# A change to a kernel

A Trainium2 kernel in raw Bass. Each change is traced through the code before it is run; then its result is given, and at the end why.

## The inputs

From the reference program:

~~~python
D_MODEL = 1024
BATCH = 1
SEQ = 128
DEPTH = 2
DEC_BATCH = 1
DEC_SEQ = 512
PAST_LEN = 128
GRID_W = 64
N_EVEN = (DEPTH + 1) // 2
N_ODD = DEPTH // 2
EPS = 1e-6
Q_BLOCK = 128
ROPE_BASE = 10000.0
B_HEADS = 8
B_KV_HEADS = 2
B_HEAD_DIM = 64
A_HEADS = 4
A_QK_DIM = 64
A_V_DIM = 128
A_CHUNK = 64
EVEN_IN = B_HEADS * B_HEAD_DIM + 2 * B_KV_HEADS * B_HEAD_DIM + A_HEADS * (2 * A_QK_DIM + 2 * A_V_DIM) + 4 * A_HEADS
EVEN_MIX = B_HEADS * B_HEAD_DIM + A_HEADS * A_V_DIM
C_HEADS = 8
C_Q_LORA = 384
C_KV_LORA = 256
C_NOPE = 64
C_ROPE = 32
C_V = 64
D_RNN = 512
RG_BLOCKS = 8
RG_BW = D_RNN // RG_BLOCKS
RG_C = 8.0
CONV_W = 4
CONV_LEFT = 2
ODD_IN = C_Q_LORA + C_KV_LORA + C_ROPE + 2 * D_RNN
ODD_MIX = C_HEADS * C_V + D_RNN
N_EXPERTS = 16
EXPERT_FF = 512
EC_CAPACITY = 2
kernel_name = 'hybrid_diffusion_prefix_step'
~~~

The reference program's inputs, by name, type and shape:

~~~text
x_prompt: float32 [1, 128, 1024]
x_sample: float32 [1, 512, 1024]
state_mlstm_C: float32 [1, 1, 2, 4, 64, 128]
state_mlstm_n: float32 [1, 1, 2, 4, 64]
state_mlstm_m: float32 [1, 1, 2, 4]
cache_gqa_k: float32 [1, 1, 128, 2, 64]
cache_gqa_v: float32 [1, 1, 128, 2, 64]
cache_mla_ckv: float32 [1, 1, 128, 256]
cache_mla_krope: float32 [1, 1, 128, 32]
state_rglru_h: float32 [1, 1, 2, 512]
c: float32 [1, 1024]
c_ctx: float32 [1024]
norm1_w: float32 [2, 1024]
norm2_w: float32 [2, 1024]
final_norm_w: float32 [1024]
ada_w: float32 [2, 1024, 6144]
ada_b: float32 [2, 6144]
ev_w_in: float32 [1, 1024, 2320]
ev_w_out: float32 [1, 1024, 1024]
gqa_q_norm: float32 [1, 64]
gqa_k_norm: float32 [1, 64]
mlstm_gate_b: float32 [1, 16]
mlstm_norm_w: float32 [1, 512]
od_w_in: float32 [1, 1024, 1696]
od_w_out: float32 [1, 1024, 1024]
mla_q_norm: float32 [1, 384]
mla_kv_norm: float32 [1, 256]
mla_w_uq: float32 [1, 384, 768]
mla_w_ukv: float32 [1, 256, 1024]
rg_conv_w: float32 [1, 4, 512]
rg_conv_b: float32 [1, 512]
rg_wa: float32 [1, 2, 8, 64, 64]
rg_ba: float32 [1, 2, 512]
rg_wx: float32 [1, 2, 8, 64, 64]
rg_bx: float32 [1, 2, 512]
rg_lambda: float32 [1, 2, 512]
router_w: float32 [2, 1024, 16]
exp_w_gate: float32 [2, 16, 1024, 512]
exp_w_up: float32 [2, 16, 1024, 512]
exp_w_down: float32 [2, 16, 512, 1024]
~~~

## The kernel

This version passes the check below. Parts that the changes do not touch are left out, as marked.

~~~python
import itertools
import math
from contextlib import ExitStack
import concourse.bass as bass
from concourse import mybir
F32 = mybir.dt.float32
F32R = mybir.dt.float32r
U32 = mybir.dt.uint32
I32 = mybir.dt.int32
BF16 = mybir.dt.bfloat16
ALU = mybir.AluOpType
ACT = mybir.ActivationFunctionType
AX = mybir.AxisListType
P = 128
D = 1024
KD = D // P
NS, NP = 512, 128
NT = NS + NP
TILES = NT // P
ST = NS // P
PT = ST
# ... lines 22 to 38 left out
CAPS, CAPP = NS * 2 // NE, NP * 2 // NE
CAP = CAPS + CAPP
FB = FF // P
class Steps:
    def __init__(self, eng, sem):
        self.eng, self.sem, self.n = eng, sem, 0
    def __call__(self, ins):
        self.n += 1
        ins.then_inc(self.sem, 1)
        return self.n
    def wait(self):
        self.eng.wait_ge(self.sem, self.n)
# ... lines 51 to 53 left out
class Carve:
    def __init__(self, ap, at=0):
        self.ap, self.at = ap, at
    def __call__(self, *dims):
        n = 1
        for d in dims:
            n *= d
        assert self.at + n <= self.ap.shape[1], (self.at, n, self.ap.shape)
        a = self.ap[:, self.at:self.at + n]
        self.at += n
        if len(dims) == 1:
            return a
        names = "abcde"[:len(dims)]
        spec = "p (" + " ".join(names) + ") -> p " + " ".join(names)
        return a.rearrange(spec, **{k: v for k, v in zip(names[1:], dims[1:])})
def build(nc, A, O):
    ctx = ExitStack()
    with ctx:
        place = {}
        def sb(name, shape, dt=F32):
            t = ctx.enter_context(nc.sbuf_tensor(name, shape, dt))
            place[name] = nc.sbuf_base - 4 * math.prod(shape[1:])
            return t
        def rounded(name, words):
            return nc.alloc_sbuf_tensor_at(name + "_rounded", [P, words], F32R, offset=place[name])[:, :]
        in_use = []
# ... lines 80 to 88 stand in the diff
        x_rows = dram("x_rows", [NT, D])
        xm_rows = dram("xm_rows", [NT, D])
        mod_rows = dram("mod_rows", [2, 2, 6 * D])
        shift_rows = dram("shift_rows", [2, 2, NE])
        ring = sb("ring", [P, 6, 4096])
        xT = sb("xT", [P, KD, NT])
        xr = sb("xr", [P, TILES, D])
        proj = sb("proj", [P, TILES, PROJ_W])
        ident = sb("ident", [P, P])
        small = sb("small", [P, 640])
        hold = sb("hold", [P, 2, D])
        psum = ctx.enter_context(nc.psum_tensor("psum", [P, 8, 512], F32))
        def bank(n, w=512):
            return psum[:, n, 0:w]
# ... lines 103 to 106 left out
        ringf = ring[:, :, :].rearrange("p a b -> p (a b)")
# ... lines 108 to 110 left out
        GRP = 4
        CHUNKS = [(l, j) for l in range(2) for j in range(3)]
# ... lines 113 to 120 left out
        def piece_source(c, k):
            l, j = CHUNKS[c]
            return A["ada_w"][l, k * P:(k + 1) * P, j * 2048:(j + 1) * 2048]
        def piece_product(pe, c, k, buf, banks):
            for g in range(GRP):
                mm = pe.matmul(psum[32 * g:32 * g + 2, banks[c % 2], :], cT[:, k::KD], buf[:, g * 512:(g + 1) * 512],
                               start=(k == 0), stop=(k == KD - 1))
            return mm
        def load_bias(sp, c, loaded):
            l, j = CHUNKS[c]
            for g in range(GRP):
                at = j * 2048 + g * 512
                sp.dma_start(modrow[32 * g:32 * g + 2, c % 2, :], A["ada_b"][l:l + 1, at:at + 512].to_broadcast([2, 512])).then_inc(loaded, 16)
        def chunk_rows(dve, own, c, banks):
            for g in range(GRP):
                q = slice(32 * g, 32 * g + 2)
                own(dve.tensor_tensor(modrow[q, c % 2, :], psum[q, banks[c % 2], :], modrow[q, c % 2, :], ALU.add))
            own.wait()
        def store_chunk(sp, c, stored):
            l, j = CHUNKS[c]
            for g in range(GRP):
                at = j * 2048 + g * 512
                sp.dma_start(mod_rows[l, :, at:at + 512], modrow[32 * g:32 * g + 2, c % 2, :]).then_inc(stored, 16)
# ... lines 144 to 194 left out
        assert R2.at + 64 + 128 <= 4 * 4096
# ... lines 196 to 200 left out
        def front():
            s = {n: sem("f0_" + n) for n in ("consts", "cin", "silu", "fixed", "ada", "row_act", "row_dve", "modT", "modcol", "recip", "diag", "tmp", "tmpa", "xhigh",
                                             "gb", "ssq", "root", "own", "mown", "turned", "mm", "act", "dve",
                                             "used", "rows", "stored0", "stored1", "bias0", "bias1", "xlow", "whigh", "wlow", "zero", "m0", "tabs", "late", "ones",
                                             "gT", "gL", "gB", "rhs", "e8", "S", "mp", "gM", "gE", "decw", "cT", "cols", "pick", "bits",
                                             "sq", "hsum", "hroot", "normed", "kcache", "rot", "roped", "group", "g_act", "g_dve", "half", "out", "aown", "down")}
            s_p = [sem(f"f0_p{i}") for i in range(NMOD)]
# ... lines 208 to 214 stand in the diff
            ROWS = 5 * KD
            MODT = (7, 0, 1, 6)
            ssq, rstd = small[:, 0:TILES], small[:, 8:8 + TILES]
# ... lines 218 to 227 left out
            plan = [("rows", 0), ("xs", 0), ("modcols", 0), ("turn", 0), ("split", 0), ("xs", 1), ("apply", 0), ("turn", 1), ("unit", 0), ("xs", 2), ("apply", 1),
                    ("turn", 2), ("unit", 1), ("xs", 3), ("apply", 2), ("turn", 3), ("unit", 2), ("evict", 0), ("xs", 4), ("apply", 3), ("turn", 4), ("unit", 3),
                    ("evict", 1), ("apply", 4), ("evict", 2), ("split", 1)]
            left = list(range(len(pieces)))
            for n in range(3, N):
                i, t = divmod(n, TILES)
                if n > 3:
                    plan.append(("unit", n))
                plan.append(("evict", n))
                if i in (1, 2, 3) and t == 2:
                    plan.append(("split", i + 1))
                if (i, t) in ((1, 0), (1, 4), (2, 0), (2, 1)):
                    plan.append(("gate", {(1, 0): 1, (1, 4): 2, (2, 0): 3, (2, 1): 4}[i, t]))
                m = n - 2 * TILES
                if 0 <= m < TILES + 3:
                    for what, tile in (("norm_c", m - 2), ("norm_b", m - 1), ("norm_a", m)):
                        if 0 <= tile < TILES:
# ... lines 245 to 254 stand in the diff
            def copied_by(g, who):
                return sum(group_copies(i)[who] for i in range(g + 1))
# ... lines 257 to 262 left out
            with nc.Block("front") as block:
                @block.sync
                def _(sp):
                    def weight(i):
                        sp.wait_ge(s["mm"], TILES * (i - 1))
                        sp.dma_start(weights[i][0], weights[i][3]).then_inc(w_in[i], 16)
                    def rope_tables():
                        sp.wait_ge(s["xlow"], TILES)
                        for dst, src in [(tabs, A["rope_b"]), (wqk[:, 0, :], A["gqa_q_norm"].to_broadcast([P, BD])),
                                         (wqk[:, 1, :], A["gqa_k_norm"].to_broadcast([P, BD])), (gtab, A["gate_tab"]), (selpair, A["selpair"]),
                                         (kc, A["cache_gqa_k"][0, 0].rearrange("s h d -> s (h d)"))]:
# ... lines 274 to 284 left out
                    sp.dma_start(c_rows[0:KD, :], A["c"].rearrange("a (k p) -> (a k) p", p=P)).then_inc(s["consts"], 16)
                    sp.dma_start(c_rows[KD:2 * KD, :], A["c_ctx"].rearrange("(k p) -> k p", p=P)).then_inc(s["consts"], 16)
                    sp.dma_start(c_rows[2 * KD:3 * KD, :], A["norm1_w"][0].rearrange("(k p) -> k p", p=P)).then_inc(s["consts"], 16)
                    sp.dma_start(c_rows[3 * KD:5 * KD, :], A["ada_b"][0, 0:2 * D].rearrange("(k p) -> k p", p=P)).then_inc(s["consts"], 16)
                    sp.dma_start(ident[:, :], A["ident"]).then_inc(s["consts"], 16)
                    for k in range(KD):
                        sp.dma_start(first_buf[k], piece_source(0, k)).then_inc(s_ada[k], 16)
                    for t in range(TILES):
                        sp.dma_start(xr[:, t, :], A["x_sample"][0, t * P:(t + 1) * P, :] if t < ST else A["x_prompt"][0]).then_inc(x_in[t], 16)
                        if t in (0, 4):
                            sp.dma_start(weights[t // 4][0], weights[t // 4][3]).then_inc(w_in[t // 4], 16)
                    sp.dma_start(gate_b, A["mlstm_gate_b"].to_broadcast([P, 16])).then_inc(s["gb"], 16)
                    sp.wait_ge(s["zero"], 1)
                    with nc.allow_non_contiguous_dma(reason="8 words"):
                        sp.dma_start(S8[0:8, 0:1], A["state_mlstm_m"][0, 0].rearrange("d (h e) -> (d h) e", e=1)).then_inc(s["m0"], 16)
                    stored = [0, 0]
                    load_bias(sp, pieces[0][0], s[f"bias{pieces[0][0] % 2}"])
                    for p, (c, k) in enumerate(pieces):
                        if p % KD == 6 and p + KD < len(pieces):
# ... lines 304 to 312 stand in the diff
                        else:
                            sp.wait_ge(s["ada"], 1)
                        sp.dma_start(mod_buf[p % NMOD], piece_source(c, k)).then_inc(s_p[p % NMOD], 16)
                        if p % KD == 3 and p > KD:
                            sp.wait_ge(s["rows"], p // KD)
                            store_chunk(sp, c - 1, s[f"stored{(c - 1) % 2}"])
                            stored[(c - 1) % 2] += GRP
                    c = pieces[-1][0]
                    late_loads()
                    sp.wait_ge(s["rows"], len(pieces) // KD)
                    store_chunk(sp, c, s[f"stored{c % 2}"])
                    stored[c % 2] += GRP
                    sp.wait_ge(s["kcache"], 1)
                    sp.dma_start(O[5][0, 0].rearrange("s h d -> s (h d)"), proj[:, PT, C_KB:C_KB + P]).then_inc(s["out"], 16)
                    sp.dma_start(O[6][0, 0].rearrange("s h d -> s (h d)"), proj[:, PT, C_VB:C_VB + P]).then_inc(s["out"], 16)
                    for i in range(2):
                        sp.wait_ge(s[f"stored{i}"], 16 * stored[i])
# ... lines 330 to 332 left out
                def _(pe):
# ... lines 334 to 369 left out
                    def piece(n):
# ... lines 371 to 375 left out
                        if k == 0 and n >= 2 * KD:
                            pe.wait_ge(s["rows"], n // KD - 1)
                        piece_product(pe, c, k, mod_buf[n % NMOD], (6, 7)).then_inc(s["used"], 1)
# ... lines 379 to 445 left out
                def _(act):
                    own = Steps(act, s["aown"])
                    def root(t):
# ... lines 449 to 451 left out
                        act.activation(rstd[:, t:t + 1], ssq[:, t:t + 1], ACT.Sqrt, scale=1.0 / D, bias=EPS).then_inc(s["root"], 1)
# ... lines 453 to 476 left out
                    def gate(step):
                        if step == 1:
# ... lines 479 to 481 left out
                            act.activation(g_b[0:GR], g_b[0:GR], ACT.Ln, bias=1.0).then_inc(s["gB"], 1)
                        elif step == 3:
                            act.wait_ge(s["gM"], 2)
                            act.activation(g_w1[0:GR], g_m[0:GR], ACT.Exp, scale=-1.0, bias=mp52[0:GR]).then_inc(s["gE"], 1)
                            act.activation(g_en[0:GR], g_en[0:GR], ACT.Exp, scale=-1.0).then_inc(s["gE"], 1)
                            act.activation(g_wk[0:GR], g_a[0:GR], ACT.Exp, bias=nme[0:GR]).then_inc(s["gE"], 1)
# ... lines 488 to 499 left out
                    for what, n in plan:
# ... lines 501 to 526 left out
                        elif what == "norm_a":
# ... lines 528 to 533 left out
                            act.activation(hroot[:, 10 * n:10 * n + 10], hsum[:, 10 * n:10 * n + 10], ACT.Sqrt, scale=1.0 / BD, bias=EPS).then_inc(s["hroot"], 1)
# ... lines 535 to 537 left out
                def _(dve):
                    own = Steps(dve, s["own"])
# ... lines 540 to 550 left out
                    def modcols():
# ... lines 552 to 560 left out
                        dve.sem_inc(s["modcol"], 1)
# ... lines 562 to 616 left out
                            dve.sem_inc(s["S"], 1)
# ... lines 618 to 714 left out
                            dve.sem_inc(s["rows"], 1)
# ... lines 716 to 737 left out
        def mlstm():
# ... lines 739 to 763 left out
            with nc.Block("mlstm") as block:
# ... lines 765 to 878 left out
                def _(act):
# ... lines 880 to 909 left out
                    for i in range(TILES):
                        if i + 1 < TILES:
                            exponent(i + 1, 0)
                        if i == TILES - 1:
                            act.wait_ge(s["sq"], i)
                            act.activation(rs[:, 0:4 * i], ssq[:, 0:4 * i], ACT.Sqrt, scale=1.0 / AV, bias=EPS).then_inc(s["root"], 1)
# ... lines 916 to 920 left out
                    act.activation(rs[:, 4 * TILES - 4:4 * TILES], ssq[:, 4 * TILES - 4:4 * TILES], ACT.Sqrt, scale=1.0 / AV, bias=EPS).then_inc(s["last_root"], 1)
                    for n, t in enumerate(order):
                        act.wait_ge(s["turned"], n + 1)
                        act.activation(xT[:, 4:8, t * P:(t + 1) * P], bank(n % 4).rearrange("p (k c) -> p k c", k=4), ACT.Copy).then_inc(s["copied"], 1)
                @block.vector
                def _(dve):
                    own = Steps(dve, s["own"])
# ... lines 928 to 1021 left out
        def attention(name, heads, scale, q_of, k_of, v_of, slots, tmp, extra=None, short=0):
            s = {n: sem(f"{name}_{n}") for n in ("s", "max", "p", "sum", "n", "na", "t", "c0", "c1", "o", "out", "own", "halves")}
            extra = extra or {}
            NB = 5
            four = tmp(4, NT)
            Pb = [four[:, n, :] for n in range(4)] + [xm[:, 1, 0:NT]]
            mx, nb, rsum, rr = (small[:, 300 + 8 * i:300 + 8 * i + NB] for i in range(4))
            units = [(h, t) for h in range(heads) for t in range(TILES)]
            wide = [t < ST for _, t in units]
# ... lines 1031 to 1037 stand in the diff
                return psum[:, b:b + 2, 0:HALF] if wide[u] else psum[:, b, short:short + P]
            def rows(u):
                return Pb[u % NB].rearrange("p (a n) -> p a n", a=2) if wide[u] else Pb[u % NB][:, 0:P]
# ... lines 1041 to 1050 left out
            with nc.Block(name) as block:
                @block.sync
                def _(sp):
                    if "sync" in extra:
                        extra["sync"](sp, s["p"])
                @block.tensor
                def _(pe):
                    def turn(u):
                        h, t = units[u]
                        wait_rows(pe, u)
                        if u >= 1:
# ... lines 1062 to 1067 stand in the diff
                    def values(pair, j, c):
                        if j == 0 and c == 0:
                            pe.wait_ge(s["c0"], TILES * (2 * pair + 2))
                            pe.wait_ge(s["c1"], ST * (2 * pair + 2))
                            if pair >= 1:
                                pe.wait_ge(s["out"], 2 * pair)
                        part = slice(c * 256, (c + 1) * 256)
# ... lines 1075 to 1083 stand in the diff
                        if i < N:
                            h, t = units[i]
                            b = 2 * (i % 2)
                            if i >= 2:
                                pe.wait_ge(s["p"], i - 1)
                            if "gpsimd" in extra and t == 0 and h >= 4:
                                pe.wait_ge(s["halves"], 2 * (h - 3))
                            parts = k_of(h, t)
                            for a in range(2 if wide[i] else 1):
                                w = slice(a * HALF, (a + 1) * HALF) if wide[i] else slice(0, short + P)
# ... lines 1094 to 1096 left out
                        if i >= NB - 1:
                            u = i - NB + 1
                            turn(u)
# ... lines 1100 to 1105 stand in the diff
                def _(dve):
                    if "vector" in extra:
                        extra["vector"](dve)
# ... lines 1109 to 1116 stand in the diff
                            own.link(dve.tensor_reduce(mx[:, i % NB:i % NB + 1], scores(i), AX.XY if wide[i] else AX.X, ALU.max))
                            if i >= NB:
                                dve.wait_ge(s["p"], i - NB + 1)
# ... lines 1120 to 1126 left out
                        if i >= NB - 1:
# ... lines 1128 to 1130 left out
                            if t == 0 and h >= NSL:
                                dve.wait_ge(s["o"], (h - NSL) // 2 + 1)
                            if wide[u]:
                                dve.tensor_copy(slots[h % NSL][:, 0:3, t * P:(t + 1) * P], psum[:, 4, 0:3 * P].rearrange("p (b c) -> p b c", c=P)).then_inc(s["c0"], 1)
                            else:
                                if h >= 4:
                                    dve.wait_ge(s["o"], (h - 4) // 2 + 1)
# ... lines 1138 to 1143 stand in the diff
                @block.scalar
                def _(act):
                    if "scalar" in extra:
                        extra["scalar"](act)
                    for i in range(N + NB - 1):
                        if i >= NB - 1 and wide[i - NB + 1]:
# ... lines 1150 to 1152 left out
                            if t == 0 and h >= NSL:
                                act.wait_ge(s["o"], (h - NSL) // 2 + 1)
                            act.activation(slots[h % NSL][:, 3:TILES, t * P:(t + 1) * P], psum[:, 5, 0:2 * P].rearrange("p (b c) -> p b c", c=P), ACT.Copy).then_inc(s["c1"], 1)
                        if i < N:
# ... lines 1157 to 1159 left out
                            act.activation(rows(i), scores(i), ACT.Exp, bias=nb[:, i % NB:i % NB + 1], scale=scale,
# ... lines 1161 to 1171 left out
                def _(pool):
                    if "gpsimd" in extra:
                        halves = Steps(pool, s["halves"])
                    for u in range(N):
                        if "gpsimd" in extra and u % TILES == 0 and u // TILES < 4:
                            if u:
                                pool.wait_ge(s["n"], u - (u + TILES - 4) // TILES)
                            extra["gpsimd"](pool, halves, u // TILES)
# ... lines 1180 to 1182 left out
                        w = NT if wide[u] else P
                        pool.tensor_scalar(Pb[u % NB][:, 0:w], Pb[u % NB][:, 0:w], rr[:, u % NB:u % NB + 1], None, ALU.mult).then_inc(s["n"], 1)
        idx = sb("idx", [CAP, NE], I32)
        gate = sb("gate", [CAP, NE])
        wv = ringf[:, 0:2 * 4096].rearrange("p (k n) -> p k n", k=KD)
# ... lines 1188 to 1190 left out
        def out_splits(l, s):
            def scalar_end(act):
                act.wait_ge(s["w"], 16)
                for k in SPLIT_FIRST[l]:
                    act.activation(wv_high[:, k, :], wv[:, k, :], ACT.Copy).then_inc(s["high"], 1)
            def vector_end(dve):
                for n, k in enumerate(SPLIT_FIRST[l]):
# ... lines 1198 to 1217 stand in the diff
            return issue
        EXPERT_W = ("exp_w_gate", "exp_w_up", "exp_w_down")
        EXPERT_ORDER = [(0, 0), (1, 0)]
        for e in range(1, NE):
            EXPERT_ORDER += [(0, e), (1, e), (2, e - 1)]
        EXPERT_ORDER.append((2, NE - 1))
        PLACE_OF = {w: m for m, w in enumerate(EXPERT_ORDER)}
# ... lines 1225 to 1231 stand in the diff
        AT_ONCE = 4
        LAST_SLOTS = (2, 3, 7, 8)
        wraw = [nc.alloc_sbuf_tensor_at(f"wraw{i}", [P, 4096], F32, offset=place[n] + 4 * at) for i, (n, at) in enumerate(SLOT_AT)]
        PARTS = 4
        SLOT_OF = [m % NSLOT for m in range(3 * NE - 4)] + list(LAST_SLOTS)
        FREED_BY = [max([x for x in range(m) if SLOT_OF[x] == SLOT_OF[m]], default=None) for m in range(3 * NE)]
        def load_piece(sp, l, m, i, ready):
            n, e = EXPERT_ORDER[m]
            w = 4096 // PARTS
            if n == 2:
                piece = A[EXPERT_W[n]][l, e].rearrange("(f p) n -> f p n", p=P)[i]
            else:
                piece = A[EXPERT_W[n]][l, e].rearrange("(p k) n -> p (k n)", p=P)[:, i * w:(i + 1) * w]
            sp.dma_start(wraw[SLOT_OF[m]][:, i * w:(i + 1) * w], piece).then_inc(ready[SLOT_OF[m]], 16)
# ... lines 1246 to 1250 left out
        def expert_semaphores(l):
            return [sem(f"x{l}_w{i}") for i in range(NSLOT)]
# ... lines 1253 to 1256 left out
        def out_and_route(l, early, ready, following, x_in, final_w=None):
            s = {n: sem(f"o{l}_{n}") for n in ("mods", "mm", "gx", "x", "sq", "root", "own", "xm", "turned", "copied",
# ... lines 1259 to 1323 left out
            ROWS, AT, ROUNDS = (B0 + NE, NE), (0, CAPS), (CAPS // 8, CAPP // 8)
# ... lines 1325 to 1328 left out
            def choose(dve, own, c):
                a, rows = aff[c], ROWS[c]
# ... lines 1331 to 1337 left out
            def root(act, t):
# ... lines 1339 to 1341 left out
                act.activation(rstd[:, t:t + 1], ssq[:, t:t + 1], ACT.Sqrt, scale=1.0 / D, bias=EPS).then_inc(s["root"], 1)
# ... lines 1343 to 1383 left out
            def scalar_prompts(act):
                act.wait_ge(s["x"], 2 * TILES)
                act.dma_start(x_rows[PT * P:(PT + 1) * P, :], xr[:, PT, :]).then_inc(s["stp"], 16)
# ... lines 1387 to 1389 left out
                act.wait_ge(s[f"row{PT % 2}"], 16 * (PT // 2))
                act.activation(xm[:, PT % 2, :], xr[:, PT, :], ACT.Copy, scale=rstd[:, PT:TILES]).then_inc(s["xm"], 1)
# ... lines 1392 to 1394 left out
                act.dma_start(xm_rows[PT * P:(PT + 1) * P, :], xm[:, PT % 2, :]).then_inc(s["rowp"], 16)
            def vector_choice(dve, own):
# ... lines 1397 to 1401 left out
                dve.sem_inc(s["top"], 1)
            def vector_chosen(dve):
                dve.wait_ge(s["it"], 4)
                dve.tensor_scalar(pick_p, spread[:, CAPS:CAPS + 2 * CAPP], token_of[:, PT:TILES], rstd[:, PT:TILES], ALU.is_equal, ALU.mult).then_inc(s["pick"], 1)
# ... lines 1406 to 1422 left out
            with nc.Block(f"out_{l}") as block:
                @block.sync
                def _(sp):
# ... lines 1426 to 1429 left out
                    sp.dma_start(mrows[4 * KD:5 * KD, :], A["norm2_w"][l].rearrange("(k p) -> k p", p=P)).then_inc(s["mrow"], 16)
                    sp.dma_start(mrows[5 * KD:5 * KD + TILES, :], A["token_ids"].rearrange("a (t p) -> (a t) p", p=P)).then_inc(s["mrow"], 16)
                    with nc.allow_non_contiguous_dma(reason="64-byte rows"):
                        sp.dma_start(rw, A["router_w"][l].rearrange("(k p) e -> p k e", p=P)).then_inc(s["mods"], 16)
# ... lines 1434 to 1436 left out
                        sp.dma_start(chan[:, 4, :], A["norm2_w"][l].rearrange("(p k) -> p k", p=P)).then_inc(s["mods"], 16)
# ... lines 1438 to 1458 left out
                def _(pe):
                    def step(u, k, first, last):
# ... lines 1461 to 1466 left out
                    def product(t, h):
# ... lines 1468 to 1472 left out
                        for at, k in enumerate(K_ORDER):
                            if u == 0 and k in split_later:
                                pe.wait_ge(s["wlow"], split_later.index(k) + 1)
                            elif u == 0:
                                pe.wait_ge(early["low"], at + 1)
# ... lines 1478 to 1540 left out
                    own = Steps(dve, s["own"])
# ... lines 1542 to 1663 left out
        def last_result(pe, t, b):
            for h in range(2):
                part = slice(h * 512, (h + 1) * 512)
# ... lines 1667 to 1669 left out
        def experts(l, ready, routed, following, x_in, final_w=None):
# ... lines 1671 to 1739 left out
            def tensor(pe):
# ... lines 1741 to 1792 left out
                def into_hidden(e, h):
# ... lines 1794 to 1801 left out
                    for k in range(4 * h, 4 * h + 4):
                        rows = xgT[:, e % 2, k, :]
# ... lines 1804 to 1816 left out
                def down(e):
# ... lines 1818 to 1826 left out
                    for f in range(FB):
                        pair = [wraw[SLOT_OF[m]][:, f * D + c * 512:f * D + (c + 1) * 512] for c in range(2)]
# ... lines 1829 to 1847 left out
            def scalar(act):
# ... lines 1849 to 1899 left out
                def result_high(c):
                    part = slice(c * 512, (c + 1) * 512)
# ... lines 1902 to 1908 left out
            def vector(dve, own):
# ... lines 1910 to 1944 left out
                def weigh_sample(e, y, c):
                    rows = slice(c * CAPS, (c + 1) * CAPS)
                    return dve.scalar_tensor_tensor(out=y[0:CAPS, c * 512:(c + 1) * 512], in0=psum[rows, down_banks(e)[0], :], scalar=gd[rows, 0, e:e + 1], in1=g2s[rows, :],
                                                    op0=ALU.mult, op1=ALU.mult)
                def weigh_prompt(e, y, q):
                    rows = quad(q, CAPP)
# ... lines 1951 to 1996 left out
                for c in range(2):
                    part = slice(c * 512, (c + 1) * 512)
# ... lines 1999 to 2027 left out
        SLOT_C = [projf[:, 5120 + 2560 * i:7680 + 2560 * i].rearrange("p (j n) -> p j n", j=TILES) for i in range(2)]
# ... lines 2029 to 2036 left out
        ROWS = [("rg_conv_w", 16), ("rg_conv_b", 4), ("rg_ba", 8), ("rg_bx", 8), ("rg_lambda", 8), ("state_rglru_h", 8)]
        NROW = 5 * KD + sum(c for _, c in ROWS)
        row_at = dict(zip([nm for nm, _ in ROWS], itertools.accumulate([5 * KD] + [c for _, c in ROWS])))
        keep = sb("keep", [P, 272])
# ... lines 2041 to 2051 left out
        def odd_weight(i):
            c, n, raw_at, parts, high_at = ODD_CUTS[i]
            if len(high_at) == 1:
                high = cube(ring_r, high_at[0], n)
                pieces = [high[:, a:b, :] for a, b in parts]
            else:
                pieces = [ring_r[:, at:at + (b - a) * n].rearrange("p (k n) -> p k n", n=n) for (a, b), at in zip(parts, high_at)]
# ... lines 2059 to 2090 left out
                own = Steps(dve, s["own"])
# ... lines 2092 to 2110 left out
        def odd_front(x_in):
# ... lines 2112 to 2145 left out
            plan = [("sel", 0), ("sel", 1), ("sel", 2), ("add", 0), ("add", 1), ("xs", 0), ("turn", 0), ("add", 2), ("xs", 1), ("sel", 3), ("apply", 0),
# ... lines 2147 to 2164 left out
            with nc.Block("odd_front") as block:
# ... lines 2166 to 2330 left out
                def _(act):
# ... lines 2332 to 2368 left out
                    def sigmoids(n):
# ... lines 2370 to 2372 left out
                        for d in (n % 2,):
                            for kind in range(2):
# ... lines 2375 to 2378 left out
                                bias = parcol(("rg_ba", "rg_bx")[kind], 4 * d + f)
# ... lines 2380 to 2410 left out
                    for what, n in plan:
# ... lines 2412 to 2461 left out
                        elif what == "root2":
                            act.wait_ge(s["sq"], 2 * TILES)
                            act.activation(rs2, ssq2, ACT.Sqrt, bias=EPS).then_inc(s["root2"], 1)
# ... lines 2465 to 2487 left out
                def _(dve):
                    own = Steps(dve, s["own"])
# ... lines 2490 to 2519 left out
                    def conv(f):
# ... lines 2521 to 2525 left out
                        dve.sem_inc(s["conv"], 1)
                    def norms():
# ... lines 2528 to 2538 left out
                        for t in range(TILES):
                            own(dve.scalar_tensor_tensor(out=po[:, t, 0:CQL], in0=po[:, t, 0:CQL], scalar=rs2[:, 2 * t:2 * t + 1], in1=nq, op0=ALU.mult, op1=ALU.mult))
                            own.link(dve.scalar_tensor_tensor(out=po[:, t, CQL:KR0], in0=po[:, t, CQL:KR0], scalar=rs2[:, 2 * t + 1:2 * t + 2], in1=nkv, op0=ALU.mult, op1=ALU.mult))
                            dve.sem_inc(s["norm"], 1)
# ... lines 2543 to 2611 left out
                def _(pool):
# ... lines 2613 to 2622 left out
                    for f in range(4):
                        pool.wait_ge(s["h"], 4 * f + 4)
                        pool.tensor_copy(cend[:, f:f + 1], th[2 * f][:, NT - 1:NT]).then_inc(s["cend"], 1)
                        pool.tensor_copy(cend[:, 4 + f:5 + f], th[2 * f + 1][:, NS:NS + 1]).then_inc(s["cend"], 1)
# ... lines 2627 to 2634 left out
                    for f in range(4):
                        pool.tensor_tensor(xT[:, 4 + f, :], xg[:, f, :], th[2 * f], ALU.mult).then_inc(s["sum"], 1)
        def final_norm(x_in, final_w):
            s = {n: sem("f_" + n) for n in ("scaled", "sel", "add", "sq", "root", "recip", "y", "out")}
# ... lines 2639 to 2643 left out
            with nc.Block("final_norm") as block:
# ... lines 2645 to 2666 left out
                def _(act):
                    act.activation(table, ident[:, 0:1], ACT.Sqrt)
                    for t in range(TILES):
# ... lines 2670 to 2675 left out
                        act.activation(rstd[:, t:t + 1], ssq[:, t:t + 1], ACT.Sqrt, scale=1.0 / D, bias=EPS).then_inc(s["root"], 1)
                @block.vector
                def _(dve):
# ... lines 2679 to 2684 left out
                    for t in range(TILES):
# ... lines 2686 to 2690 left out
                            dve.wait_ge(s["recip"], t + 1)
                            dve.scalar_tensor_tensor(out=xr[:, t, :], in0=xr[:, t, :], scalar=rstd[:, t:t + 1], in1=nw, op0=ALU.mult, op1=ALU.mult).then_inc(s["y"], 1)
                        if t + 2 < TILES:
# ... lines 2694 to 2700 stand in the diff
        def even_values(h, t, j):
            g = h // 4
            if t < ST and j == 0:
                return vctx[:, g * 64:g * 64 + 64]
            return proj[:, (j - 1) if t < ST else PT, C_VB + g * 64:C_VB + g * 64 + 64]
        def later_queries(pool, halves, j):
# ... lines 2707 to 2716 stand in the diff
        odd_front(x_in)
        clear_semaphores()
        early = {n: sem("e1_" + n) for n in ("w", "gm", "x", "high", "low")}
        tmp = Carve(ringf, MLA_TOP)
        slots = SLOT_C + [tmp(TILES, NS), tmp(TILES, NS)]
        attention("mla", CH, CQK ** -0.5, lambda h, t: qT2[0:CQK, h, t * P:(t + 1) * P],
                  lambda h, t: [kT2[0:CQK, h, 0:NT] if t < ST else kT2[0:CQK, h, NT:NT + P]],
                  lambda h, t, j: v2[j if t < ST else TILES][:, h * CV:(h + 1) * CV], slots, tmp, extra={"sync": out_loads(1, A["od_w_out"][0], early), **out_splits(1, early)})
        ready = expert_semaphores(1)
        x_in = [sem(f"x2_in{t}") for t in range(TILES)]
        final_w = sem("f_w")
        out_and_route(1, early, ready, None, x_in, final_w)
        final_norm(x_in, final_w)
def tables():
    import numpy as np
    def rope(half):
        inv = (np.float32(10000.0) ** (-np.arange(half, dtype=np.float32) / np.float32(half))).astype(np.float32)
        t = np.arange(NS)
# ... lines 2735 to 2746 left out
    for d in range(2):
        for t in range(TILES):
            for h in range(AH):
                p = 32 * d + AH * t + h
                step = t if t == PT or d == 0 else ST - 1 - t
# ... lines 2752 to 2760 left out
def kernel(**inputs):
# ... lines 2762 to 2765 left out
    arrays, A = {}, {}
    for name, a in [*inputs.items(), *tables().items()]:
        a = np.ascontiguousarray(a)
        arrays[f"in_{name}_dram"] = a
        A[name] = nc.dram_tensor(f"in_{name}_dram", a.shape, mybir.dt.from_np(a.dtype), kind="ExternalInput").ap()
# ... lines 2771 to 2774 left out
~~~

## The check

Each version is built for the chip and then run in the instruction-level simulator with its race detector on. The run must end, and the outputs must be finite and agree with the reference within bounds. A version can fail by a data race, a semaphore race, a deadlock, NaN or inf, wrong values, a read of memory that it has not written, or a refusal by the build. The simulator fills memory that was never written with NaN and refuses most reads of bytes that still belong to an earlier tile.

## Change 1, to the kernel above

~~~diff
--- before.py
+++ after.py
@@ -80,9 +80,9 @@
         def sem(name):
             in_use.append(nc.alloc_semaphore(name))
             return in_use[-1]
-        def clear_semaphores():
-            nc.clear_and_free_semaphores(in_use)
-            in_use.clear()
+        def clear_semaphores(keep=()):
+            nc.clear_and_free_semaphores([x for x in in_use if x not in keep])
+            in_use[:] = keep
             nc.all_engine_barrier()
         def dram(name, shape):
             return nc.dram_tensor(name, shape, F32, kind="Internal").ap()
@@ -208,7 +208,7 @@
             s_ada = [sem(f"f0_ada{k}") for k in range(KD)]
             x_in = [sem(f"f0_x{t}") for t in range(TILES)]
             w_in = [sem(f"f0_w{i}") for i in range(NCUT)]
-            pieces = [(c, k) for c in range(1, len(CHUNKS)) for k in range(KD)]
+            pieces = [(c, k) for c in range(1, 3) for k in range(KD)]
             first_buf = [projf[:, 2048 * i:2048 * (i + 1)] for i in range(5)] + mod_buf
             junk = turned_q.rearrange("p a b -> p (a b)")[:, 0:D]
             diag = roped.rearrange("p a b -> p (a b)")[:, 0:2 * P].rearrange("p (a c) -> p a c", a=2)
@@ -245,10 +245,9 @@
                             plan.append((what, tile))
                 if i == 4:
                     plan += [("group", g) for g in {0: [0, 1, 2, 3], 1: [4, 5, 6], 2: [7, 8, 9], 3: [10, 11, 12], 4: [13, 14, 15]}[t]]
-                for _ in range(2):
-                    if left and n >= 3:
-                        plan.append(("piece", left.pop(0)))
-            plan += [("piece", p) for p in left]
+                if left:
+                    plan.append(("piece", left.pop(0)))
+            assert not left
             groups = [("kc", PT)] + [(w, t) for t in range(TILES) for w in ("q", "kmq", "mk")]
             def group_copies(g):
                 return {"kc": (0, 1), "q": (1, 0), "kmq": (0, 2), "mk": (1, 0)}[groups[g][0]]
@@ -304,9 +303,9 @@
                             if c >= 2 and p > KD:
                                 sp.wait_ge(s[f"stored{(c + 1) % 2}"], 16 * stored[(c + 1) % 2])
                             load_bias(sp, c + 1, s[f"bias{(c + 1) % 2}"])
-                        if p in (9, 19, 29):
-                            weight(2 + p // 10)
-                        if p == 10:
+                        if p in (4, 9, 14):
+                            weight(2 + p // 5)
+                        if p == 5:
                             rope_tables()
                         if p >= NMOD:
                             sp.wait_ge(s["used"], p - NMOD + 1)
@@ -1031,7 +1030,7 @@
             N = len(units)
             NSL = len(slots)
             HALF = NT // 2
-            STEPS = ((0,), (1,), (2,), (3,), (4, 5), (6,), (7,), (8,), (9, 10), ())
+            STEPS = ((0,), (1,), (2,), (3,), (4, 5), (6,), (7,), (8,), (9,), ())
             ctxT = xm[:, 0, 0:4 * P].rearrange("p (h n) -> p h n", h=4)
             def scores(u):
                 b = 2 * (u % 2)
@@ -1062,6 +1061,11 @@
                             pe.wait_ge(s["c0"], u)
                         if wides(u):
                             pe.wait_ge(s["c1"], wides(u))
+                        pair, step = divmod(u - 2 * TILES, 2 * TILES)
+                        if step == 0 and pair >= 1:
+                            pe.wait_ge(s["out"], 2 * pair)
+                        if step == 2 * TILES - 1 and pair >= 0:
+                            values(pair, TILES, 0)
                         for j in range(TILES if wide[u] else 1):
                             mm = pe.transpose(psum[:, 4 + j // 3, (j % 3) * P:(j % 3 + 1) * P], Pb[u % NB][:, j * P:(j + 1) * P], ident[:, :])
                         mm.then_inc(s["t"], 1)
@@ -1075,9 +1079,10 @@
                         for r in range(2):
                             h = 2 * pair + r
                             if j < TILES:
-                                pe.matmul(psum[64 * r:64 * r + 64, 6 + c, 0:256], v_of(h, 0, j), slots[h % NSL][:, j, part], start=(j == 0), stop=(j == TILES - 1))
+                                pe.matmul(psum[64 * r:64 * r + 64, 6, part], v_of(h, 0, j), slots[h % NSL][:, j, part], start=(j == 0 and c == 0), stop=(j == TILES - 1),
+                                          skip_group_check=True)
                             else:
-                                mm = pe.matmul(psum[64 * r:64 * r + 64, 7, 256:256 + P], v_of(h, PT, 0), ctxT[:, h % 4, :], start=True, stop=True)
+                                mm = pe.matmul(psum[64 * r:64 * r + 64, 5, 256:256 + P], v_of(h, PT, 0), ctxT[:, h % 4, :], start=True, stop=True)
                         if j == TILES:
                             mm.then_inc(s["o"], 1)
                     for i in range(N + NB - 1):
@@ -1100,6 +1105,8 @@
                             if u >= 2 * TILES:
                                 for n in STEPS[u % (2 * TILES)]:
                                     values(u // (2 * TILES) - 1, n // 2, n % 2)
+                        if "tensor" in extra:
+                            extra["tensor"](pe, i)
                     for n in range(2 * TILES + 1):
                         values(heads // 2 - 1, n // 2, n % 2)
                 @block.vector
@@ -1109,8 +1116,8 @@
                     own = Steps(dve, s["own"])
                     def take(pair):
                         dve.wait_ge(s["o"], pair + 1)
-                        dve.tensor_copy(xT[:, pair, 0:256], psum[:, 6, 0:256]).then_inc(s["out"], 1)
-                        dve.tensor_copy(xT[:, pair, 256:NT], psum[:, 7, 0:NT - 256]).then_inc(s["out"], 1)
+                        dve.tensor_copy(xT[:, pair, 0:NS], bank(6)).then_inc(s["out"], 1)
+                        dve.tensor_copy(xT[:, pair, NS:NT], psum[:, 5, 256:256 + P]).then_inc(s["out"], 1)
                     for i in range(N + NB - 1):
                         if i < N:
                             dve.wait_ge(s["s"], i + 1)
@@ -1138,6 +1145,8 @@
                                 dve.tensor_copy(ctxT[:, h % 4, :], psum[:, 4, 0:P]).then_inc(s["c0"], 1)
                             if u % (2 * TILES) == 9 and u > 9:
                                 take(u // (2 * TILES) - 1)
+                        if "vector_rows" in extra:
+                            extra["vector_rows"](dve, own, i)
                     if "vector_end" in extra:
                         extra["vector_end"](dve)
                     take(heads // 2 - 1)
@@ -1198,20 +1207,73 @@
                     dve.wait_ge(s["high"], n + 1)
                     dve.tensor_tensor(wv_low[:, k, :], wv[:, k, :], wv_high[:, k, :], ALU.subtract).then_inc(s["low"], 1)
             return {"scalar_end": scalar_end, "vector_end": vector_end}
-        def out_loads(l, w_out, s):
+        def next_modulation():
+            s = {n: sem("m1_" + n) for n in ("in0", "in1", "used", "rows", "bias", "stored")}
+            pieces = [(c, k) for c in range(3, len(CHUNKS)) for k in range(KD)]
+            buf = [spare[:, 2048 * i:2048 * (i + 1)] for i in range(2)]
+            unit_of = {5 + 3 * p // 2: p for p in range(len(pieces))}
+            def load(sp, p):
+                c, k = pieces[p]
+                if p == 0:
+                    load_bias(sp, 3, s["bias"])
+                    load_bias(sp, 4, s["bias"])
+                if p == 11:
+                    sp.wait_ge(s["rows"], 1)
+                    store_chunk(sp, 3, s["stored"])
+                if p == 15:
+                    sp.wait_ge(s["stored"], 16 * GRP)
+                    load_bias(sp, 5, s["bias"])
+                if p == 19:
+                    sp.wait_ge(s["rows"], 2)
+                    store_chunk(sp, 4, s["stored"])
+                if p >= 2:
+                    sp.wait_ge(s["used"], p - 1)
+                sp.dma_start(buf[p % 2], piece_source(c, k)).then_inc(s[f"in{p % 2}"], 16)
+            def finish(sp):
+                sp.wait_ge(s["rows"], 3)
+                store_chunk(sp, 5, s["stored"])
+                sp.wait_ge(s["stored"], 16 * GRP * 3)
+            def tensor(pe, i):
+                if i not in unit_of:
+                    return
+                p = unit_of[i]
+                c, k = pieces[p]
+                pe.wait_ge(s[f"in{p % 2}"], 16 * (p // 2 + 1))
+                if k == 0 and c > 3:
+                    pe.wait_ge(s["rows"], c - 3)
+                piece_product(pe, c, k, buf[p % 2], (7, 7)).then_inc(s["used"], 1)
+            def vector_rows(dve, own, i):
+                p = unit_of.get(i - 1)
+                if p is None or p % KD < KD - 1:
+                    return
+                c = pieces[p][0]
+                dve.wait_ge(s["used"], p + 1)
+                dve.wait_ge(s["bias"], 16 * GRP * max(2, c - 2))
+                chunk_rows(dve, own, c, (7, 7))
+                dve.sem_inc(s["rows"], 1)
+            return {"load": load, "finish": finish, "count": len(pieces), "tensor": tensor, "vector_rows": vector_rows}
+        def out_loads(l, w_out, s, ahead=None):
+            BEFORE_ROWS = (7, 13, 16, 23, 24)
             def issue(sp, scored):
+                if ahead:
+                    for p in range(2):
+                        ahead["load"](sp, p)
                 sp.dma_start(wv, w_out.rearrange("(k p) n -> p k n", p=P)).then_inc(s["w"], 16)
                 if l == 0:
                     for cond in range(2):
                         sp.dma_start(hold[:, cond, :], mod_rows[l, cond:cond + 1, 2 * D:3 * D].to_broadcast([P, D])).then_inc(s["gm"], 16)
                 for t in range(TILES):
                     if l == 0:
+                        for p in range(BEFORE_ROWS[t - 1] if t else 2, BEFORE_ROWS[t]):
+                            ahead["load"](sp, p)
                         sp.wait_ge(scored, TILES * (((t + 1) * D - 1) // NT + 1))
                     if l:
                         src = x_rows[t * P:(t + 1) * P, :]
                     else:
                         src = A["x_sample"][0, t * P:(t + 1) * P, :] if t < ST else A["x_prompt"][0]
                     sp.dma_start(xr[:, t, :], src).then_inc(s["x"], 16)
+                if ahead:
+                    ahead["finish"](sp)
                 if l:
                     for cond in range(2):
                         sp.dma_start(hold[:, cond, :], mod_rows[l, cond:cond + 1, 2 * D:3 * D].to_broadcast([P, D])).then_inc(s["gm"], 16)
@@ -1225,7 +1287,7 @@
         assert place["xT"] == place["ring"] + 4 * 6 * 4096 and place["xr"] == place["xT"] + 4 * KD * NT
         assert place["xm"] == place["hold"] + 4 * 2 * D
         PROJ_SLOT = (TILES * PROJ_W - 4096) // 8 * 8
-        sb("extra", [P, 4096])
+        spare = sb("extra", [P, 4096])
         SLOT_AT = [("ring", 4 * 4096), ("ring", 5 * 4096), ("extra", 0), ("proj", PROJ_SLOT), ("ring", 2 * 4096), ("ring", 0), ("ring", 3 * 4096), ("ring", 4096),
                    ("xT", 0), ("xT", 4096), ("hold", 0)]
         NSLOT = len(SLOT_AT)
@@ -2694,7 +2756,6 @@
                             add(t + 2)
         front()
         mlstm()
-        clear_semaphores()
         def even_keys(h, t):
             keys = slice(0, NT) if t < ST else slice(NT - P, NT + P)
             return [k[h // 4][:, keys] for k in (k_high, k_low)]
@@ -2707,10 +2768,13 @@
             halves.link(pool.tensor_copy(q_pair[64:P, 4 + j], qT[64:P, j]))
             halves.link(pool.tensor_tensor(q_pair[0:64, 4 + j], qT[64:P, j], q_pair[64:P, 4 + j], ALU.subtract))
         early = {n: sem("e0_" + n) for n in ("w", "gm", "x", "high", "low")}
+        ahead = next_modulation()
         tmp = Carve(ringf, ML_AT)
         slots = [proj[:, :, 0:512], proj[:, :, C_QA:C_QA + 512], tmp(TILES, NS), tmp(TILES, NS)]
         attention("gqa", BH, BD ** -0.5, lambda h, t: q_pair[:, h, t * P:(t + 1) * P],
-                  even_keys, even_values, slots, Carve(ringf, 5 * 4096), extra={"sync": out_loads(0, A["ev_w_out"][0], early), "gpsimd": later_queries, **out_splits(0, early)}, short=P)
+                  even_keys, even_values, slots, Carve(ringf, 5 * 4096), extra={"sync": out_loads(0, A["ev_w_out"][0], early, ahead), "gpsimd": later_queries, "tensor": ahead["tensor"],
+                                             "vector_rows": ahead["vector_rows"], **out_splits(0, early)}, short=P)
+        clear_semaphores(list(early.values()))
         ready = expert_semaphores(0)
         x_in = [sem(f"x1_in{t}") for t in range(TILES)]
         out_and_route(0, early, ready, odd_ahead(), x_in)
~~~

### Trace

1. The hunks, in order.
- `clear_semaphores(keep=())` frees all but `keep`.
- `front`: `pieces` shrinks to chunks 1 and 2 (16 pieces), one piece per unit, `assert not left`.
- `weight` loads move to p = 4, 9, 14 and `rope_tables` to p = 5; they touch `s["mm"]`, `s["xlow"]`, `s["used"]`.
- `STEPS` loses n = 10.
- `turn` gains a wait on `s["out"]` and a call `values(pair, TILES, 0)`.
- `values`: both halves go to bank 6, `start` only at j = 0, c = 0; the prompt product goes to bank 5, columns 256:384.
- PE hook `extra["tensor"]`; `take` reads bank 6 and bank 5; DVE hook `vector_rows`.
- `next_modulation`: chunks 3 to 5 through `spare`, bank 7, `modrow`, `cT`, `mod_rows[1]`, six `m1_` semaphores.
- `out_loads` interleaves `ahead["load"]` with the `xr` loads.
- `spare` names the `extra` tensor.
- The clear after `mlstm()` moves behind the first attention and keeps `early`.

2. The front plan. `w_in[t // 4]`, `weight(2..4)` and `i == 4` indicate five cuts, so N = 25; the line defining N is left out. Units 3..24 give 22 slots for 16 pieces, and piece p is planned at unit 3 + p, so `assert not left` holds.

3. Can SP block on a unit that needs a piece not yet loaded? `weight(2)` at p = 4 waits `mm` ≥ 5 (units 0..4). Pieces planned before unit 4 are 0 only, already issued. `weight(3)` at p = 9 waits `mm` ≥ 10; units up to 9 follow pieces 0..5. `weight(4)` at p = 14 waits `mm` ≥ 15; units up to 14 follow pieces 0..10. Conversely unit 10 needs weight 2 (p = 4), unit 15 weight 3 (p = 9), unit 20 weight 4 (p = 14). Reaching p = 14 needs `used` ≥ 14 − NMOD, pieces planned by unit 16 at the latest. No cycle forms. `rope_tables` waits `xlow` ≥ 5, whose increments are left out.

4. Bank 6. With `start=(j == 0 and c == 0)`, r = 0 and r = 1 write partitions 0:64 and 64:128, different quadrants. The Trainium skill, "PSUM — Partial Sum Buffer", states that a first matmul clears the bits of the whole bank over its quadrants, and that a later group in disjoint columns finds clear bits and overwrites. n runs 0..9 as (0,0), (0,1), (1,0)…: (0,1) overwrites columns 256:512 and j ≥ 1 accumulates. The sums are right.

5. `STEPS` by step: 0→0, 1→1, 2→2, 3→3, 4→(4,5), 5→6, 6→7, 7→8, 8→9, 9→nothing. n = 10 comes from `turn` at step 9: u = 19 is pair 0, u = 29 pair 1, u = 39 pair 2. The tail loop runs n = 0..10 for pair 3. `s["o"]` counts 1..4 as before.

6. Bank 5 is now shared by the transposes j = 3, 4 (columns 0:256, read by ACT, `c1`), the prompt product and `take`. Does the prompt matmul at `turn(19)` meet ACT's read for unit 18? `turn` first executes `pe.wait_ge(s["c1"], wides(u))`; `wides` is left out, and by its use it covers earlier wide units. Unit 19 has t = 4, not wide, so it transposes into bank 4 only. `take(0)` runs at u = 19 after `wait_ge(s["o"], 1)`. `turn(20)`: `divmod(10, 10)` = (1, 0), so it waits `out` ≥ 2 before writing bank 5. ACT's read for unit 20 follows those transposes. `turn(30)` waits `out` ≥ 4. In the tail, `values(3, 0, 0)` waits `out` ≥ 6. Each bank-5 access is ordered.

7. Deadlock from the earlier n = 10? `take(0)` needs `o` = 1, issued in `turn(19)` before the transposes that DVE's copy of unit 19 needs. `turn(19)` waits `c0` ≥ 19, delivered at DVE's previous trip. The chain runs forward.

8. The piece schedule. `unit_of` keys are 5 + 3p//2: p = 0→5, 1→6, 2→8, 7→15, 8→17, 15→27, 16→29, 23→39. `vector_rows` fires at i = 16, 28, 40, below 44. PE at i = 17 waits `rows` ≥ 1 (DVE i = 16, which needs `used` ≥ 8 from PE i = 15); at i = 29 it waits `rows` ≥ 2. This orders the next `start` in bank 7 after DVE's read. Buffer reuse: load p waits `used` ≥ p − 1, the product of piece p − 2. `in{p % 2}` has one DMA in flight at a time.

9. SP's `scored` waits: ((t+1)·1024 − 1)//640 + 1 = 2, 4, 5, 7, 8, so 10, 20, 25, 35, 40. Before them come pieces up to 6, 12, 15, 22, 23. `p` ≥ 10 needs PE past i = 9, pieces 0..2 loaded. Piece 7 is due at i = 15, after. `p` ≥ 20 needs pieces due before i = 19 (0..9); piece 13 is due at 24. `p` ≥ 25 needs up to piece 12; piece 16 is due at 29. `p` ≥ 35 needs up to piece 19; piece 23 is due at 39. Load 15 waits `used` ≥ 14 (i = 24), load 22 waits `used` ≥ 21 (i = 35). All are reachable.

10. `bias`: p = 0 issues eight DMAs, 128. Chunks 3 and 4 wait 64·2 = 128, the full count. Chunk 5's four loads issue at p = 15, after SP's `rows` ≥ 1 at p = 11, so after DVE passed the chunk-3 wait, but not after the chunk-4 wait at i = 28. That second wait for 128 was already met once on the same engine, so later increments cannot meet it falsely. Chunk 5 waits 64·3 = 192, the total.

11. `stored`: 64 from chunk 3 at p = 11; p = 15 waits 64 before overwriting `modrow` slot 1, and chunk 4's store issues only at p = 19. `finish` waits 192. Slot 0 (chunk 4) and slot 1 (chunk 3) were last read by front's stores, waited on at `stored{i}`.

12. Do `cT` and `modrow` survive into attention? Their definitions are left out (lines 108 to 120). Previously the attention used neither; now it uses both, `cT` held across `mlstm`, and these two write, among others, `small[:, 300:…]`, `xm`, `xT`, `ring`, `proj`, `hold` and `xr`. The printed lines show no overlap. `spare` is 4096 words, two halves of 2048, and as `wraw` slot 2 it is loaded only in `out_and_route`, after the new barrier.

13. Semaphores live at once. `front`: 59 names, NMOD, 8, 5 and about 5, near 80. `mlstm`'s set is left out. Then 5 + 6 + 13. The Trainium skill, "Trainium Architecture — The Big Picture", gives 256 per core; the printed part is about 105. All new names are fresh allocations, so no stale count is reused. The call passes a list, `in_use[:] = keep` retains `early`, and `odd_front`'s later clear frees it.

14. The removed clear took its `all_engine_barrier` with it, between `mlstm` and attention. `front()` and `mlstm()` already follow each other as separate blocks, and what a block boundary enforces is not printed; the Trainium skill does not say.

15. Weighing: every printed wait count closes, with no certain fault. The riskiest new access is DVE's read of `psum[:, 5, 256:256 + P]` against the next transposes, closed by `pe.wait_ge(s["out"], 2 * pair)` in `turn`. The open points are the placement of `cT` and `modrow`, the lost barrier and the semaphore total. The forecast is a pass.

Verdict before the run: it passes the check (chance of passing: 66 in 100).

### Result

The version passed the check.

## Why change 1 passed

A near version failed with a data race:

~~~text
PsumBankConflict: PSUM bank conflict (core 0): Activation READ(psum) and the earlier PE WRITE(psum) both use PSUM bank 5, partitions 0-31, and nothing orders them: the earlier instruction is PE instruction #1278 and engine Activation is only synchronized with PE instructions through #1275.
Prior Instruction I-2970 :  PE Matmult out=[dt.float32@psum_set+2816:[[4096, 64], [1, 128]]] in=[dt.float32@xm_set:[[2048, 128], [1, 128]], dt.float32@proj_set+9936:[[11620, 128], [1, 64]]] start_tensor_calc=True stop_tensor_calc=True tile_size=(128, 64) tile_position=(0, 0) 
[cut]
~~~

From that version to this one:

~~~diff
--- before.py
+++ after.py
@@ -1031,5 +1031,5 @@
             NSL = len(slots)
             HALF = NT // 2
-            STEPS = ((0,), (1,), (2,), (3,), (4, 5), (6,), (7,), (8,), (9, 10), ())
+            STEPS = ((0,), (1,), (2,), (3,), (4, 5), (6,), (7,), (8,), (9,), ())
             ctxT = xm[:, 0, 0:4 * P].rearrange("p (h n) -> p h n", h=4)
             def scores(u):
@@ -1062,4 +1062,9 @@
                         if wides(u):
                             pe.wait_ge(s["c1"], wides(u))
+                        pair, step = divmod(u - 2 * TILES, 2 * TILES)
+                        if step == 0 and pair >= 1:
+                            pe.wait_ge(s["out"], 2 * pair)
+                        if step == 2 * TILES - 1 and pair >= 0:
+                            values(pair, TILES, 0)
                         for j in range(TILES if wide[u] else 1):
                             mm = pe.transpose(psum[:, 4 + j // 3, (j % 3) * P:(j % 3 + 1) * P], Pb[u % NB][:, j * P:(j + 1) * P], ident[:, :])
~~~

The fragile place is PSUM bank 5. The change makes it hold three things: the transposes j = 3, 4 (columns 0:256, read by ScalarE), the prompt product in `psum[64 * r:64 * r + 64, 5, 256:256 + P]`, and `take`'s read. The rule comes from the Trainium skill, "PSUM — Partial Sum Buffer": two engines in one bank × quadrant collide even at disjoint columns. The message applies the same rule.

In the near version `STEPS` kept `(9, 10)`, so the prompt matmul followed `turn(18)`, after the transposes that carry `s["t"]`. ScalarE's copy of unit 18 then had no order against it. I-2970 has that matmul's shape: offset 2816 = 5·512 + 256, 64 partitions, operands in `xm` and `proj`. The gap #1275 to #1278 fits the two n = 9 matmuls and r = 0 of n = 10. The reader is likely the copy that increments `c1`. The kernel before the change had `(9, 10)` too, but wrote bank 7, which that copy never reads.

Here `values(pair, TILES, 0)` sits in `turn` at step 9, behind `pe.wait_ge(s["c1"], wides(u))`. The wait `pe.wait_ge(s["out"], 2 * pair)` holds the next transposes behind `take`; removing it alone is not run. The pass settles nothing about the chip.

The trace in hindsight. Step 6 decided it: it set the prompt matmul in `turn(19)` against ScalarE's read of unit 18 and closed it with the `c1` wait. Step 15 ranked `take`'s read riskiest; the near run names the ScalarE pair.

Step 13 is false in "59 names": the tuple holds 14 + 9 + 14 + 14 + 14 = 65, so the sum is near 86 and 110, not "near 80" and "about 105".

Steps 2, 3, 6 (`wides`), 12 and 13 rested on left-out lines, step 14 on what a block boundary enforces, which is not printed. For the simulator, the pass settles the placement of `cT` and `modrow`, the semaphore total and the dropped barrier.

To carry over. When a matmul output moves into a PSUM bank that another engine reads, list every reader of that bank × quadrant, disjoint columns included. Check that each such read in the same block either waits, directly or through another engine's waits, on an increment carried by that matmul, by a later matmul or transpose or by a drain behind it, or is waited for before it, directly or in the same way.
